# A change to a kernel

A Trainium2 kernel in Tile. Each change is traced through the code before it is run; then its result is given, and at the end why.

## The inputs

From the reference program:

~~~python
D_MODEL = 1024
BATCH = 1
SEQ = 1024
DEPTH = 1
DEC_BATCH = 8
DEC_SEQ = 4
PAST_LEN = 4096
PAGE_SIZE = 128
HEAD_DIM = 64
A_HEADS = 8
A_KV_HEADS = 2
A_WINDOW = 128
B_GROUPS = ((128, 1), (512, 4), (2048, 16))
B_HEADS_PER_GROUP = 4
B_HEADS = 3 * B_HEADS_PER_GROUP
D_FF = 4 * D_MODEL
CONV_W = 3
BLOCK = 128
RMS_EPS = 1e-6
NEG_INF = -1e30
QA = A_HEADS * HEAD_DIM
KVA = A_KV_HEADS * HEAD_DIM
QB = B_HEADS * HEAD_DIM
B_OUT = B_HEADS_PER_GROUP * HEAD_DIM
IN_SPLITS = (QA, KVA, KVA, QB, QB, QB, D_MODEL, D_MODEL)
IN_COLS = QA + 2 * KVA + 3 * QB + 2 * D_MODEL
kernel_name = "hybrid_swa_sink_dilated_convffn_step"
F32 = jnp.float32
_drawn_inputs = setup_inputs
def setup_inputs(seed: int = 0) -> dict:
    key = jax.random.key(seed)
    ks = jax.random.split(key, 24)
    nrm = lambda k, shape, scale: jax.random.normal(k, shape, F32) * scale
    bh = B_HEADS_PER_GROUP
    return {
        "x_prompt": nrm(ks[0], (BATCH, SEQ, D_MODEL), 1.0),
        "x_sample": nrm(ks[1], (DEC_BATCH, DEC_SEQ, D_MODEL), 1.0),
        "cache_a_kv": nrm(ks[2], (DEPTH, DEC_BATCH, min(A_WINDOW, PAST_LEN), 2, A_KV_HEADS, HEAD_DIM), 1.0),
        "cache_b1_kv": nrm(ks[3], (DEPTH, DEC_BATCH, min(B_GROUPS[0][0], PAST_LEN), 2, bh, HEAD_DIM), 1.0),
        "cache_b2_kv": nrm(ks[4], (DEPTH, DEC_BATCH, min(B_GROUPS[1][0], PAST_LEN), 2, bh, HEAD_DIM), 1.0),
        "cache_b3_kv": nrm(ks[5], (DEPTH, DEC_BATCH, min(B_GROUPS[2][0], PAST_LEN), 2, bh, HEAD_DIM), 1.0),
        "state_conv": nrm(ks[6], (DEPTH, DEC_BATCH, CONV_W - 1, D_FF), 1.0),
        "w_in": nrm(ks[7], (DEPTH, D_MODEL, IN_COLS), D_MODEL ** -0.5),
        "sinks_a": nrm(ks[8], (DEPTH, A_HEADS), 0.5),
        "w_branch_a": nrm(ks[9], (DEPTH, QA, D_MODEL), QA ** -0.5),
        "w_branch_b": nrm(ks[10], (DEPTH, B_OUT, D_MODEL), B_OUT ** -0.5),
        "w_out": nrm(ks[11], (DEPTH, D_MODEL, D_MODEL), D_MODEL ** -0.5),
        "norm_mix_pre": 1.0 + nrm(ks[12], (DEPTH, D_MODEL), 0.05),
        "norm_mix_post": 1.0 + nrm(ks[13], (DEPTH, D_MODEL), 0.05),
        "norm_ffn_pre": 1.0 + nrm(ks[14], (DEPTH, D_MODEL), 0.05),
        "norm_ffn_post": 1.0 + nrm(ks[15], (DEPTH, D_MODEL), 0.05),
        "w_up": nrm(ks[16], (DEPTH, D_MODEL, 2 * D_FF), D_MODEL ** -0.5),
        "conv_w": nrm(ks[17], (DEPTH, CONV_W, D_FF), CONV_W ** -0.5),
        "conv_b": nrm(ks[18], (DEPTH, D_FF), 0.02),
        "w_down": nrm(ks[19], (DEPTH, D_FF, D_MODEL), D_FF ** -0.5),
    }
def setup_inputs(seed=0):
    import zlib
    import numpy as np
    out = dict(_drawn_inputs(seed))
    spreads = {}
    factors = {'conv_b': 4.753}
    for name, (base, spread) in spreads.items():
        noise = np.random.default_rng([zlib.crc32(name.encode()), seed]).standard_normal(out[name].shape)
        drawn = base * np.exp(spread * noise) if base else spread * noise
        out[name] = __import__('jax').numpy.asarray(drawn.astype(out[name].dtype))
    for name, factor in factors.items():
        out[name] = (out[name] * factor).astype(out[name].dtype)
    return out
~~~

## The kernel

This version passes the check below. Parts that the changes do not touch are left out, as marked.

~~~python
from collections import deque
from contextlib import ExitStack
import numpy as np
import concourse.bass as bass
import concourse.tile as tile
from concourse import mybir
from concourse._compat import with_exitstack
F32 = mybir.dt.float32
F32R = mybir.dt.float32r
AF = mybir.ActivationFunctionType
OP = mybir.AluOpType
AX = mybir.AxisListType
PSUM = bass.MemoryType.PSUM
D = 1024
SEQ = 1024
NS = 32
T = SEQ + NS
CH = 352
NCH = 3
KT = D // 128
FT = 32
BIG = 1e30
EPS = 1e-6
GROUPS = ((128, 1), (512, 4), (2048, 16))
def natural(t, g, pos):
    if g < 2:
        return t[:, pos:pos + 128]
    if g == 2:
        r, i = divmod(pos, 256)
        return t[:, 0:SEQ].rearrange("p (i r) -> p r i", r=4)[:, r, i:i + 128]
    s = pos // 64
    return t[:, 0:SEQ].rearrange("p (j s) -> p s j", s=16)[:, s:s + 2, :]
def split(t, g, pos):
    return t.rearrange("p (s j) -> p s j", s=2) if g == 3 else t
@with_exitstack
def trunk(ctx, tc, a):
    nc = tc.nc
    pe, act, dve, pool, sp = nc.tensor, nc.scalar, nc.vector, nc.gpsimd, nc.sync
    ctx.enter_context(tc.manual_schedule())
    const = ctx.enter_context(tc.tile_pool(name="const", bufs=1))
    wpool = ctx.enter_context(tc.tile_pool(name="wpool", bufs=1))
    cpool = ctx.enter_context(tc.tile_pool(name="cpool", bufs=1))
    tpool = ctx.enter_context(tc.tile_pool(name="tpool", bufs=1))
    spool = ctx.enter_context(tc.tile_pool(name="spool", bufs=1))
    psum = ctx.enter_context(tc.tile_pool(name="psum", bufs=8, space=PSUM))
    dram = ctx.enter_context(tc.tile_pool(name="dram", bufs=1, space=bass.MemoryType.DRAM))
    def T_(name, dt=F32, n=T):
        return tpool.tile([128, n], dt, name=name, tag="T", bufs=17, padded_shape=[128, 1074])
    def bank(name="bank", dt=F32):
        return psum.tile([128, 512], dt, name=name, tag="bank")
    def C_(name):
        return cpool.tile([128, KT, CH], F32R, name=name, tag="C", bufs=6)
    ident = const.tile([128, 128], F32, name="ident")
    gfp = const.tile([128, KT], F32, name="gfp")
    small = {}
    def tiny(name, n=1, bufs=4):
        return spool.tile([128, n], F32, name=name, tag=f"tiny_{name}", bufs=bufs, padded_shape=[128, max(n, 3)])
    def as32(ap):
        return ap.bitcast(F32)
    def w_load(src, n=1024):
        raw = wpool.tile([128, n], F32, name="raw", tag="raw", bufs=2, padded_shape=[128, 1024])
        sp.dma_start(raw, src)
        return raw
    def w_split(raw, tiles=None, eng=None):
        n = raw.shape[1]
        if tiles is None:
            h = wpool.tile([128, n], F32R, name="wh", tag="W", bufs=6, padded_shape=[128, 1024])
            l = wpool.tile([128, n], F32R, name="wl", tag="W", bufs=6, padded_shape=[128, 1024])
        else:
            h, l = tiles
        act.copy(h, raw)
        (eng or pool).tensor_tensor(l, raw, as32(h), op=OP.subtract)
        return h, l
    class Stream:
        def __init__(self, units, eng):
            self.units, self.eng = units, eng
            self.raw, self.hl = {}, {}
        def load(self, i):
            if i < len(self.units) and i not in self.raw:
                src, n, mk = self.units[i]
                self.raw[i] = w_load(src, n)
        def cut(self, i, eng=None):
            if i < len(self.units) and i not in self.hl:
                self.load(i)
                mk = self.units[i][2]
                self.hl[i] = w_split(self.raw[i], mk() if mk else None, eng or self.eng)
                self.load(i + 1)
                self.load(i + 2)
        def get(self, i):
            self.cut(i)
            return self.hl[i]
    def rstd_of(ssq, rows):
        n = ssq.shape[1]
        v, s, r, t = (tiny(x, n, 2) for x in "vsrt")
        p = slice(rows[0], rows[1])
        dve.tensor_scalar(v[p], ssq[p], 1.0 / D, EPS, op0=OP.mult, op1=OP.add)
        act.activation(s[p], v[p], AF.Sqrt)
        dve.reciprocal(r[p], s[p])
        dve.tensor_tensor(t[p], r[p], r[p], op=OP.mult)
        dve.tensor_tensor(t[p], t[p], v[p], op=OP.mult)
        dve.tensor_scalar(t[p], t[p], -0.5, 1.5, op0=OP.mult, op1=OP.add)
        dve.tensor_tensor(r[p], r[p], t[p], op=OP.mult)
        return r
    def row(name):
        g = T_("row_" + name, n=D)
        src = a[name]
        sp.dma_start(g, bass.AP(tensor=src.tensor, offset=src.offset, ap=[[0, 128], [1, D]]))
        return g
    def to_features(xn, rows, hh, hl, c0):
        r0, r1 = rows
        n = r1 - r0
        for half in range(2):
            p = bank("tr")
            pv = p.rearrange("p (k t) -> p k t", k=4)
            for k in range(4):
                kk = 4 * half + k
                pe.transpose(pv[:, k, :n], xn[r0:r1, kk * 128:(kk + 1) * 128], ident[r0:r1, r0:r1])
            oh = hh[:, 4 * half:4 * half + 4, c0:c0 + n]
            ol = hl[:, 4 * half:4 * half + 4, c0:c0 + n]
            act.copy(oh, pv[:, :, :n])
            dve.tensor_tensor(ol, pv[:, :, :n], as32(oh), op=OP.subtract)
    hT = [(C_("hh"), C_("hl")) for _ in range(NCH)]
    xs = {}
    def load_x(c):
        for i in range(3):
            n = 96 if i == 2 else 128
            t0 = c * CH + i * 128
            x = xs[c, i] = T_("x", n=D)
            sp.dma_start(x[:n], a["x"][t0:t0 + n])
    ssqs = {}
    def first_square(c, i):
        n = 96 if i == 2 else 128
        if i == 0:
            ssqs[c] = tiny("ssq", 3, 2)
            dve.memset(ssqs[c], 1.0)
        scr = T_("scr", n=D)
        act.activation(scr[:n], xs[c, i][:n], AF.Square, accum_out=ssqs[c][:n, i:i + 1])
        if i == 2:
            ssqs[c] = rstd_of(ssqs[c], (0, 128))
    def first_scale(c, i, gain):
        n = 96 if i == 2 else 128
        x = xs[c, i]
        dve.scalar_tensor_tensor(x[:n], x[:n], ssqs[c][:n, i:i + 1], gain[:n], op0=OP.mult, op1=OP.mult)
    def first_turn(c, i):
        n = 96 if i == 2 else 128
        to_features(xs.pop((c, i)), (0, n), *hT[c], i * 128)
    def product(ps, terms, mid=None, late=False):
        mm = []
        for wh, wl, xh, xl in terms:
            mm += [(wh, xh), (wl, xh), (wh, xl)]
        if late:
            mm = mm[0::3] + mm[1::3] + mm[2::3]
        for i, (w, x) in enumerate(mm):
            if mid is not None and i == len(mm) // 2:
                mid()
            pe.matmul(ps, lhsT=w, rhs=x, start=(i == 0), stop=(i == len(mm) - 1))
    def unit_terms(hl, xh, xl, nk=KT, k0=0):
        h, l = (t.rearrange("p (k c) -> p k c", c=128) for t in hl)
        return [(h[:, k0 + k], l[:, k0 + k], xh[:, k], xl[:, k]) for k in range(nk)]
    p1 = ExitStack()
    w1 = p1.enter_context(tc.tile_pool(name="w1", bufs=1))
    cfgs = [("a", 0, 0)] + [("b", g, hp) for g in (3, 2, 1) for hp in range(2)]
    order = []
    for kind, g, hp in cfgs:
        if kind == "a":
            order += [(5, "v", kind, g, hp), (4, "k", kind, g, hp)] + [(j, "q", kind, 0, j) for j in range(4)]
        else:
            o = (g - 1) * 2 + hp
            order += [(18 + o, "v", kind, g, hp), (12 + o, "k", kind, g, hp), (6 + o, "q", kind, g, hp)]
    units = [(a["w_in"][ct], 1024, None) for ct, *_ in order]
    tab_order = [(kind, g, hp) for _, what, kind, g, hp in order if what == "q"]
    ab_of = {}
    seq2 = []
    def add2(kind, j):
        seq2.append((kind, j))
        units.append((a["w_in"][24 + j] if kind == "ga" else a["w_in"][32 + j], 1024, None)
                     if kind != "y" else (a["w_ab"][j], 768, None))
    for j in (0, 1):
        add2("ga", j)
        add2("gb", j)
    for x in (("y", 0), ("ga", 2), ("y", 1), ("gb", 2), ("ga", 3), ("gb", 3)):
        add2(*x)
    for j in range(2, KT):
        add2("y", j)
        if j + 3 < KT:
            add2("ga", j + 2)
            add2("gb", j + 2)
    add2("ga", KT - 1)
    add2("gb", KT - 1)
    ws = Stream(units, dve)
    nsink = const.tile([128, 8], F32, name="nsink")
    psink = const.tile([128, 8], F32, name="psink")
    sink_s = const.tile([128, 4], F32, name="sink_s")
    sk = a["sinks"]
    def load_sinks():
        sp.dma_start(psink, bass.AP(tensor=sk.tensor, offset=sk.offset, ap=[[0, 128], [1, 8]]))
        for i in range(2):
            for h in range(4):
                sp.dma_start(sink_s[32 * h:32 * h + 32, i:i + 1],
                             bass.AP(tensor=sk.tensor, offset=sk.offset + 4 * i + h, ap=[[0, 32], [1, 1]]))
        dve.tensor_scalar(nsink, psink, -1.0, None, op0=OP.mult)
        dve.tensor_scalar(sink_s[:, 2:4], sink_s[:, 0:2], -1.0, None, op0=OP.mult)
    qkv_s = dram.tile([48, NS, 64], F32, name="qkv_s")
    o_a = [None] * 4
    run = [None, None]
    def perm_cols(dst, g, c):
        n = CH if c < 2 else CH - NS
        t0 = c * CH
        if g < 2:
            return dst[:, t0:t0 + n], (lambda s: s[:, 0:n])
        d = 4 if g == 2 else 16
        v = dst[:, 0:SEQ].rearrange("p (r i) -> p r i", r=d)[:, :, t0 // d:(t0 + n) // d]
        return v, (lambda s: s[:, 0:n].rearrange("p (i r) -> p r i", r=d))
    flip = [0]
    def evac(dst, src, scale=None, eng=None):
        flip[0] = (flip[0] + 1) % 3
        if eng == "act" or (eng is None and flip[0]):
            act.activation(dst, src, AF.Copy, scale=1.0 if scale is None else scale)
        elif scale is None:
            dve.tensor_copy(dst, src)
        else:
            dve.tensor_scalar(dst, src, scale, None, op0=OP.mult)
    def store_prompt(t, g, hp, kv):
        if g == 0:
            sp.dma_start(a["p_a"][kv], t[:, 896:1024])
        elif g == 1:
            sp.dma_start(a["p_1"][hp, kv], t[:, 896:1024])
        elif g == 2:
            sp.dma_start(a["p_2"][hp, kv].rearrange("p (r i) -> p r i", r=4),
                           t[:, 0:SEQ].rearrange("p (r i) -> p r i", r=4)[:, :, 128:256])
        else:
            sp.dma_start(a["p_3"][hp, kv], t[:, 0:SEQ])
    def store_sample(ct, kind, what, g, hp, st):
        p = bank("trs")
        pe.transpose(p[:NS, :128], st, ident)
        r = w1.tile([NS, 128], F32, name="srow", tag="srow", bufs=1)
        act.copy(r, p[:NS, :128])
        act.dma_start(qkv_s[2 * ct:2 * ct + 2].rearrange("h t d -> t h d"), r.rearrange("t (h d) -> t h d", h=2))
        if what != "q":
            o = a[("s_a", "s_1", "s_2", "s_3")[g]]
            win = o.shape[1]
            kv = 0 if what == "k" else 1
            act.dma_start(o[:, win - 4:win, kv, hp * 128:(hp + 1) * 128], r)
    def v_tokens(vT):
        vt = T_("vtok", n=SEQ)
        for half in range(2):
            p = bank("trv")
            for i in range(4):
                o = (4 * half + i) * 128
                pe.transpose(p[:, i * 128:(i + 1) * 128], vT[:, o:o + 128], ident)
            evac(vt[:, half * 512:(half + 1) * 512], p)
        return vt
# ... lines 253 to 255 left out
    def slot(g, i):
        return (i % 2) * 4 + i // 2 if g == 2 else i
    def stat_ap(t, g, s=0):
        if g == 3:
            return bass.AP(tensor=t.tensor, offset=t.offset + 4 * s, ap=[[64, 64], [8, 8], [1, 4]])
        ap = [[16, 128], [2048, 2], [1, 16]] if g == 2 else [[4, 128], [512, 8], [1, 4]]
        return bass.AP(tensor=t.tensor, offset=t.offset, ap=ap)
    def store_stat(g, hp, t):
        d = stats[g, hp] = dram.tile([SEQ, 4], F32, name=f"stat{g}{hp}")
        if g == 3:
            for s in range(2):
                sp.dma_start(stat_ap(d, 3, s), t[64 * s:64 * s + 64])
        else:
            sp.dma_start(stat_ap(d, 2), t.rearrange("p (e r) x -> p e (r x)", e=2))
    def load_stat(g, hp):
        if g == 3:
            return
        d = stats[g + 1, hp]
        t = past[hp] = w1.tile([128, 8, 4], F32, name="past", tag="past", bufs=2)
        sp.dma_start(t.rearrange("p (e r) x -> p e (r x)", e=2) if g == 2 else t, stat_ap(d, g))
    def attention(n, kind, g, hp, q, k, vt):
# ... lines 277 to 296 left out
        if kind == "b":
            had = past.pop(hp, None)
            if g > 1:
                out = w1.tile([128, 8, 4], F32, name="stat", tag="stat", bufs=2)
        def scores(i):
            s = st[i] = dict(kb=blocks[i])
            nk = 128 * len(blocks[i])
            S = [bank("S") for _ in range(2)]
# ... lines 305 to 310 left out
            P = s["P"] = w1.tile([128, 2, nk], F32, name="P", tag="P", bufs=3, padded_shape=[128, 2, 256])
# ... lines 312 to 333 left out
        def scale(i):
# ... lines 335 to 343 left out
            if old is not None:
# ... lines 345 to 353 left out
                wb = s["wb"] = w1.tile([128, 2, 64], F32, name="wb", tag="wb", bufs=2)
# ... lines 355 to 357 left out
        def turn(i):
            s = st[i]
            m = len(s["kb"])
            PT = bank("PT")
            for h in range(2):
                for j in range(m):
                    o = (h * m + j) * 128
                    pe.transpose(PT[:, o:o + 128], s["P"][:, h, j * 128:(j + 1) * 128], ident)
            yield 0.22 * m
            n = 256 * m
            PTs = s["PTs"] = w1.tile([128, n], F32, name="PTs", tag="PTs", bufs=2, padded_shape=[128, 512])
            act.copy(PTs, PT[:, :n])
        def values(i):
            s = st[i]
            m = len(s["kb"])
            O = s["O"] = bank("O")
# ... lines 374 to 396 left out
    flying = []
    waiting = deque()
    RANK = (2, 0, 1, 3)
    def attention_step():
        cost = 0.0
        if not waiting and nexts:
            waiting.extend(attention(*nexts.popleft()))
        if waiting:
            i, stages = waiting.popleft()
            flying.append([i, stages, 0])
        parts = []
# ... lines 408 to 414 left out
        for _, p in sorted(parts, key=lambda z: z[0]):
# ... lines 416 to 420 left out
    def load_tab(n):
        if n < len(tab_order) and n not in tabs:
            kind, g, hp = tab_order[n]
            tabs[n] = tab = w1.tile([128, 2, 256], F32, name="tab", tag="tab", bufs=2)
            w = 128 if g == 3 else 256
            ti = hp if kind == "a" else 4 + (g - 1) * 2 + hp
            sp.dma_start(tab[:, :, :w], a["tab_p"][ti, :, :, :w])
    SO = {}
    def sample_group(si, cts, g):
        KC = 8
        qs = w1.tile([128, 64], F32, name="qs", tag="qs", bufs=2)
        kn = w1.tile([128, 2, 4, 64], F32, name="kn", tag="kn", bufs=1)
        base, d0 = qkv_s.tensor, qkv_s.offset
        HS = NS * 64
        sp.dma_start(qs, bass.AP(tensor=base, offset=d0 + cts[0][0] * HS, ap=[[cts[0][1] * HS, 4], [64, NS], [1, 64]]))
# ... lines 436 to 444 left out
        tab = w1.tile([128, 132], F32, name="stab", tag="stab", bufs=1)
        sp.dma_start(tab, a["tab_s"][si])
        S = w1.tile([128, 132], F32, name="sS", tag="sS", bufs=1)
        NC = 128 // KC
        tiles = {}
        def load(x, i):
            t = w1.tile([128, KC, 64], F32, name="kv", tag="kv", bufs=6)
            sp.dma_start(t, a["kv_s"][si, x, :, i * KC:(i + 1) * KC])
            tiles[x, i] = t
        for i in range(4):
            load(0, i)
        for _ in range(5):
# ... lines 457 to 481 left out
        o = const.tile([128, 64], F32, name=f"so{si}", tag=f"so{si}")
# ... lines 483 to 486 left out
        def gather(t):
            part = w1.tile([128, 64], F32, name="part", tag="part", bufs=2)
            dve.tensor_reduce(part, t.rearrange("p k d -> p d k"), axis=AX.X, op=OP.add)
            dve.tensor_tensor(o, o, part, op=OP.add)
# ... lines 491 to 502 left out
    sa = const.tile([128, 2, 64], F32, name="sa")
    sb = const.tile([128, 2, 64], F32, name="sb")
    def cut_tile(src, name, n=T):
        h, l = T_(name + "h", F32R), T_(name + "l", F32R)
        act.copy(h[:, 0:n], src[:, 0:n])
        dve.tensor_tensor(l[:, 0:n], src[:, 0:n], as32(h[:, 0:n]), op=OP.subtract)
        return h, l
# ... lines 510 to 569 left out
    copies = deque(copies)
    def copy_rows():
        if copies:
            o, s = copies.popleft()
            sp.dma_start(o, s)
# ... lines 575 to 577 left out
    OA, OB = [], []
    credit = [0.0, 0.0]
    def beat(us, ratio=1.0, ratio2=1.4):
        credit[0] = min(credit[0] + us * ratio, us)
        if credit[0] > 0 and (flying or waiting or nexts):
            credit[0] -= attention_step()
        elif ends and not (flying or waiting or nexts):
            ends.popleft()()
        credit[1] = min(credit[1] + us * ratio2, 2 * us)
        while aux2 and credit[1] > 0:
            try:
                credit[1] -= next(aux2[0])
            except StopIteration:
                aux2.popleft()
# ... lines 592 to 595 left out
    g0 = row("g_mix_pre")
    sp.dma_start(ident, a["ident"])
    ws.load(0)
    ws.load(1)
    load_x(1)
    for i in range(3):
        first_square(0, i)
    pool.tensor_tensor(xs[0, 1], xs[0, 1], g0, op=OP.mult)
    ws.cut(0, pool)
    first_scale(0, 0, g0)
    first_scale(0, 2, g0)
# ... lines 607 to 609 left out
    first_turn(0, 2)
    ws.cut(1, pool)
    for i in range(3):
        first_square(1, i)
    load_x(2)
    norms = deque()
    for x in range(12):
        norms.append([])
        c, y = divmod(x, 6)
        if y < 2:
            norms[-1] += [lambda c=c, i=i: first_scale(c + 1, i, g0) for i in ((0, 1), (2,))[y]]
# ... lines 621 to 626 left out
    DT = 12 * 0.1495
    def finish_unit(ct, what, kind, g, hp, dst, stt):
        h_ = 0 if kind == "a" else hp
        store_sample(ct, kind, what, g, h_, stt)
        if what != "q":
            store_prompt(dst, g, h_, 0 if what == "k" else 1)
# ... lines 633 to 636 left out
        else:
            nexts.append((hp if kind == "a" else 10 - 2 * g + hp, kind, g, hp, dst, kvq["k"], kvq["v"]))
            if kind == "a" and hp == 3:
                for i in range(2):
                    aux2.append(sample_group(i, ((i, 2), (8 + i, 0), (10 + i, 0)), 0))
                aux2.append(sample_a())
            elif kind == "b" and hp == 1:
                o = 4 * (g - 1)
                aux2.append(sample_group(1 + g, ((12 + o, 1), (24 + o, 1), (36 + o, 1)), g))
                if g == 1:
                    aux2.append(sample_b())
    later = deque()
    def next_norm():
        for step in norms.popleft() if norms else ():
            step()
    sched = [(u, c) for c in range(NCH) for u in range(3)]
    sched += [(u, c) for u in range(3, len(order)) for c in range(NCH)]
    live = {}
    for n, (u, c) in enumerate(sched):
        ct, what, kind, g, hp = order[u]
        hl = ws.get(u)
        if c == 0:
            live[u] = (T_(what + "T", n=SEQ), w1.tile([128, NS], F32, name="stt", tag="stt", bufs=3))
        dst, stt = live[u]
        ps = bank("dense")
        pc = ps[:, 0:CH]
        product(pc, unit_terms(hl, *hT[c]), (lambda: beat(DT)) if n > 5 else next_norm, n < 6 and u == 0)
        d, sh = perm_cols(dst, g, c)
        sc = -0.125 if what == "q" else None
        evac(d, sh(pc), sc)
        if c == 2:
            evac(stt, pc[:, CH - NS:CH], sc)
        if n < 6:
            next_norm()
        if n == 0:
            ws.cut(2, pool)
        if n == 7 or (n >= 9 and c == 0):
            ws.cut(3 if n == 7 else u + 1)
            if u >= 3:
                ws.cut(u + 2)
        while later:
            later.popleft()()
        beat(DT)
        if n % 6 == 5:
            copy_rows()
        if c == 2:
            later.append(lambda z=(ct, what, kind, g, hp, dst, stt): finish_unit(*z))
    u0 = len(order)
    sig = {}
    mixed = None
    mpool = None
    def end_branch(hp):
        OB.append(cut_tile(run[hp], "ob", SEQ))
        run[hp] = None
    ends += [lambda: end_branch(0), lambda: end_branch(1)]
    raw_sig = deque()
    def end_sig():
        k = raw_sig.popleft()
        act.activation(sig[k], sig[k], AF.Sigmoid)
    wo = {}
    def wo_next():
        if len(wo) < KT:
            k = (len(wo) + 3) % KT
            tl = (T_("woh", F32R, D), T_("wol", F32R, D)) if k > 2 else None
            wo[k] = w_split(w_load(a["w_out"][k]), tl, dve)
    visits = [(n, range(NCH)) for n in range(len(seq2))]
    i = seq2.index(("y", 0))
    assert seq2[i:i + 3] == [("y", 0), ("ga", 2), ("y", 1)]
    visits[i:i + 3] = [(i, (0, 1)), (i + 1, range(NCH)), (i + 2, (0, 1)), (i, (2,)), (i + 2, (2,))]
    fed = u0 + 1
    for n, cols in visits:
        kind, j = seq2[n]
        hl = ws.get(u0 + n)
        while later:
            later.popleft()()
        if kind == "y" and j < 2:
            while flying or waiting or nexts or ends or (2 in cols and aux2):
                beat(1.0)
            while raw_sig:
                end_sig()
            if j:
                due.append(True)
            if j == 0 and 2 in cols:
                p1.close()
                mpool = ctx.enter_context(tc.tile_pool(name="mpool", bufs=1))
                mixed = mpool.tile([128, KT, T], F32, name="mixed", tag="M")
        if kind != "y":
            sig[kind, j] = T_("sig")
        for c in cols:
            cs = slice(c * CH, (c + 1) * CH)
            if kind != "y":
                ps = bank("dense")[:, 0:CH]
                product(ps, unit_terms(hl, *hT[c]), lambda: beat(DT, ratio2=1.75))
                if c == 0:
                    raw = bool(flying or waiting or nexts)
                act.activation(sig[kind, j][:, cs], ps, AF.Copy if raw else AF.Sigmoid)
                if raw and c == 2:
                    raw_sig.append((kind, j))
                beat(DT, ratio2=1.75)
                if raw_sig and not (flying or waiting or nexts):
                    end_sig()
                if (kind, j, c) == ("ga", 2, 1):
                    due.append(True)
            else:
                h, l = (t.rearrange("p (k c) -> p k c", c=128) for t in hl)
                pa = bank("dense")[:, 0:CH]
                product(pa, [(h[:, k], l[:, k], OA[k][0][:, cs], OA[k][1][:, cs]) for k in range(4)])
                beat(DT, ratio2=1.75)
                pb = bank("dense")[:, 0:CH]
                product(pb, [(h[:, 4 + k], l[:, 4 + k], OB[k][0][:, cs], OB[k][1][:, cs]) for k in range(2)])
                beat(DT / 2, ratio2=1.75)
                if j == KT - 1:
                    m = mixed[:, j, cs]
                    if c == 0:
                        y7 = T_("y7")
                    act.copy(m, pa)
                    act.copy(y7[:, cs], pb)
                else:
                    sga, sgb = sig["ga", j][:, cs], sig["gb", j][:, cs]
                    dve.tensor_tensor(sga, pa, sga, op=OP.mult)
                    dve.tensor_tensor(sgb, pb, sgb, op=OP.mult)
                    if mixed is not None:
                        cs = slice(0 if len(cols) == 1 else c * CH, (c + 1) * CH)
                        pool.tensor_tensor(mixed[:, j, cs], sig["ga", j][:, cs], sig["gb", j][:, cs], op=OP.add)
            if kind == "gb" and j == KT - 1:
                m = mixed[:, j, cs]
                dve.tensor_tensor(m, m, sig["ga", j][:, cs], op=OP.mult)
                dve.tensor_tensor(y7[:, cs], y7[:, cs], sig["gb", j][:, cs], op=OP.mult)
                dve.tensor_tensor(m, m, y7[:, cs], op=OP.add)
            if c == cols[0] and (kind, j) != ("ga", 2) and (j, cols) != (0, (2,)):
                fed += 1
                ws.cut(fed)
            if n >= len(seq2) - 2:
                wo_next()
                if c == 1:
                    wo_next()
        if n % 2:
            copy_rows()
    x2d = dram.tile([T, D], F32, name="x2d")
    while len(wo) < KT:
        wo_next()
    gpost = row("g_mix_post")
    gpre = row("g_ffn_pre")
    h2 = []
    def token_tile(i):
        c, s = divmod(i, 3)
        return c * CH + (0, 128, 224)[s], (32 if s == 2 else 0)
    def cut_mixed(i):
        t0, _ = token_tile(i)
        h, l = T_("mh", F32R, D), T_("ml", F32R, D)
        h, l = (t.rearrange("p (k t) -> p k t", k=KT) for t in (h, l))
        src = mixed[:, :, t0:t0 + 128]
        act.copy(h, src)
        (pool if i else dve).tensor_tensor(l, src, as32(h), op=OP.subtract)
        return h, l
    def post(i, ps, x):
        t0, r0 = token_tile(i)
        c, s = divmod(i, 3)
        p = slice(r0, 128)
        sq = tiny("sq", 6, 2)
        junk = bank("junk")
        for half in range(2):
            act.activation(junk, ps[half], AF.Square, accum_out=sq[:, half:half + 1])
        ssq = tiny("ssq", 1, 2)
        dve.tensor_tensor(ssq, sq[:, 0:1], sq[:, 1:2], op=OP.add)
        r = rstd_of(ssq, (0, 128))
        for half in range(2):
            hs = slice(512 * half, 512 * half + 512)
            dve.scalar_tensor_tensor(ps[half], ps[half], r, gpost[:, hs], op0=OP.mult, op1=OP.mult)
        for half in range(2):
            hs = slice(512 * half, 512 * half + 512)
            dve.tensor_tensor(x[:, hs], x[:, hs], ps[half], op=OP.add)
        sp.dma_start(x2d[t0 + r0:t0 + 128], x[p])
        sq2 = tiny("sq", 6, 2)
        for half in range(2):
            act.activation(junk, x[:, 512 * half:512 * half + 512], AF.Square, accum_out=sq2[:, half:half + 1])
        ssq2 = tiny("ssq", 1, 2)
        dve.tensor_tensor(ssq2, sq2[:, 0:1], sq2[:, 1:2], op=OP.add)
        r2 = rstd_of(ssq2, (0, 128))
        dve.scalar_tensor_tensor(x, x, r2, gpre, op0=OP.mult, op1=OP.mult)
        yield
        if s == 0:
            h2.append((C_("h2h"), C_("h2l")))
        hh, hl = h2[c]
        c0 = s * 128
        n = 128 - r0
        qs = []
        for half in range(2):
            q = bank("tr3")
            qs.append(q.rearrange("p (k t) -> p k t", k=4))
            for k in range(4):
                kk = 4 * half + k
                pe.transpose(qs[half][:, k], x[:, kk * 128:(kk + 1) * 128], ident)
        for half in range(2):
            ks = slice(4 * half, 4 * half + 4)
            act.copy(hh[:, ks, c0:c0 + n], qs[half][:, :, r0:])
        for half in range(2):
            ks = slice(4 * half, 4 * half + 4)
            dve.tensor_tensor(hl[:, ks, c0:c0 + n], qs[half][:, :, r0:], as32(hh[:, ks, c0:c0 + n]), op=OP.subtract)
        yield
    up_units = []
    for f in range(FT):
        up_units.append((a["w_up"][f], 1024, None))
        up_units.append((a["w_up"][FT + f], 1024, None))
        up_units.append((a["w_down"][f], 1024, lambda: (T_("wdh", F32R, D), T_("wdl", F32R, D))))
    us = Stream(up_units, pool)
    mhl = cut_mixed(0)
    pend = deque()
    for i in range(9):
        t0, r0 = token_tile(i)
        x = T_("x3", n=D) if i % 3 == 2 else wpool.tile([128, D], F32, name="x3", tag="raw", bufs=2)
        sp.dma_start(x, a["x"][t0:t0 + 128])
        mh, ml = mhl
        if i + 1 < 9:
            mhl = cut_mixed(i + 1)
        ps = [bank("dense") for _ in range(2)]
        for n in range(KT):
            k = (n + 3) % KT if i == 0 else n
            h, l = wo[k]
            mm = [(mh, h, 0), (mh, h, 1), (mh, l, 0), (mh, l, 1), (ml, h, 0), (ml, h, 1)]
            for m, (s, w, half) in enumerate(mm):
                pe.matmul(ps[half], lhsT=s[:, k], rhs=w[:, 512 * half:512 * half + 512],
                          start=(n == 0 and m < 2), stop=(n == KT - 1 and m >= 4))
            if n == 4 and len(pend) > 1:
                next(pend.popleft())
        if i == 8:
            us.load(0)
            us.cut(0)
        pend.append(post(i, ps, x))
        next(pend[-1])
        copy_rows()
    cws = T_("cws", n=FT * 20)
    cw = cws[:, 0:FT * 4].rearrange("p (f x) -> p f x", x=4)
    sp.dma_start(cw, a["conv"])
    stc = cws[:, FT * 4:FT * 20].rearrange("p (f x) -> p f x", x=16)
    sp.dma_start(stc, a["state"])
    sp.dma_start(gfp, a["g_ffn_post"])
    ncv = T_("ncv", n=FT * 18).rearrange("p (f x) -> p f x", x=18)
    acc = mpool.tile([128, KT, T], F32, name="acc", tag="M")
    uhl = {}
    def down(f, ct, c):
        cs = slice(c * CH, (c + 1) * CH)
        uh, ul = uhl[f]
        wh, wl = us.hl[3 * f + 2]
        ws_ = slice(ct * 128, (ct + 1) * 128)
        ps = bank("dense")[:, 0:CH]
        product(ps, [(wh[:, ws_], wl[:, ws_], uh[:, cs], ul[:, cs])])
        if f == 0:
            act.copy(acc[:, ct, cs], ps)
        else:
            dve.tensor_tensor(acc[:, ct, cs], ps, acc[:, ct, cs], op=OP.add)
    todo = deque()
    for f in range(FT):
        at, cv = T_("a", n=1074), T_("cv", n=1072)
        us_ = T_("u")
        fr = at[:, 1026:1074].rearrange("p (b s) -> p b s", s=6)
        pool.memset(at[:, 0:2], 0.0)
        pool.tensor_copy(fr[:, :, 0:2], stc[:, f].rearrange("p (b s) -> p b s", s=2))
        for part in range(2):
            hl = us.get(3 * f + part)
            for c in range(NCH):
                cs = slice(c * CH, (c + 1) * CH)
                n = CH if c < 2 else CH - NS
                if pend and (f, part, c) in ((0, 0, 1), (0, 0, 2)):
                    next(pend.popleft())
                ps = bank("dense")[:, 0:CH]
                product(ps, unit_terms(hl, *h2[c]))
                if part == 0:
                    act.copy(at[:, 2 + c * CH:2 + c * CH + n], ps[:, :n])
                    if c == 2:
                        act.copy(fr[:, :, 2:6], ps[:, n:].rearrange("p (b s) -> p b s", s=4))
                        w = [cw[:, f, x:x + 1] for x in range(4)]
                        dve.tensor_scalar(cv, at[:, 0:1072], w[0], w[3], op0=OP.mult, op1=OP.add)
                        dve.scalar_tensor_tensor(cv, at[:, 1:1073], w[1], cv, op0=OP.mult, op1=OP.add)
                        dve.scalar_tensor_tensor(cv, at[:, 2:1074], w[2], cv, op0=OP.mult, op1=OP.add)
                        act.activation(cv, cv, AF.Gelu_apprx_tanh)
                        pool.tensor_copy(ncv[:, f, 0:2], at[:, 1024:1026])
                        pool.tensor_copy(ncv[:, f, 2:18].rearrange("p (b s) -> p b s", s=2), fr[:, :, 4:6])
                else:
                    dve.tensor_tensor(us_[:, c * CH:c * CH + n], ps[:, :n], cv[:, c * CH:c * CH + n], op=OP.mult)
                    if c == 2:
                        gs = cv[:, 1026:1072]
                        gs = bass.AP(tensor=gs.tensor, offset=gs.offset, ap=[list(gs.ap[0]), [6, 8], [1, 4]])
                        dve.tensor_tensor(us_[:, SEQ:T].rearrange("p (b s) -> p b s", s=4),
                                          ps[:, n:].rearrange("p (b s) -> p b s", s=4), gs, op=OP.mult)
                for _ in range(4):
                    if todo:
                        down(*todo.popleft())
                nxt = {(0, 0): 1, (0, 1): 2, (1, 0): 3}.get((part, c))
                if nxt:
                    us.cut(3 * f + nxt)
        uh, ul = T_("uh", F32R), T_("ul", F32R)
        act.copy(uh, us_)
        dve.tensor_tensor(ul, us_, as32(uh), op=OP.subtract)
        uhl[f] = (uh, ul)
        if f < FT - 2:
            todo += [(f, ct, c) for ct in range(KT) for c in range(NCH)]
        if f % 2:
            copy_rows()
        if f == FT - 2:
            sp.dma_start(a["ncv"][:, :f], ncv[:, :f])
    sp.dma_start(a["ncv"][:, FT - 2:], ncv[:, FT - 2:])
    while copies:
        copy_rows()
    ones = tiny("ones", 1, 1)
    dve.memset(ones, 1.0)
    xs4 = {}
    def load4(i):
        t0, r0 = token_tile(i)
        xs4[i] = T_("x4", n=D)
        sp.dma_start(xs4[i], x2d[t0:t0 + 128])
    def final(c, sqs):
        ss = bank("ss")
        for s in range(3):
            t0 = (0, 128, 224)[s]
            for n, sq in enumerate(sqs):
                pe.matmul(ss[:, s:s + 1], lhsT=sq[:, t0:t0 + 128], rhs=ones, start=(n == 0), stop=(n == len(sqs) - 1))
        r = rstd_of(ss[:, 0:3], (0, 128))
        yield
        for s in range(3):
            t0, r0 = token_tile(3 * c + s)
            x = xs4.pop(3 * c + s)
            for half in range(2):
                p = bank("fin")
                for k in range(4):
                    pe.transpose(p[:, k * 128:(k + 1) * 128], acc[:, 4 * half + k, t0:t0 + 128], ident)
                hs = slice(512 * half, 512 * half + 512)
                dve.scalar_tensor_tensor(x[:, hs], p, r[:, s:s + 1], x[:, hs], op0=OP.mult, op1=OP.add)
            sp.dma_start(a["y"][t0 + r0:t0 + 128], x[r0:])
            yield
    for i in range(3):
        load4(i)
    step = iter(())
    for c in range(NCH):
        cs = slice(c * CH, (c + 1) * CH)
        sqs = []
        for ct in range(KT):
            ws_ = slice(ct * 128, (ct + 1) * 128)
            ps = bank("dense")[:, 0:CH]
            product(ps, [(us.hl[3 * f + 2][0][:, ws_], us.hl[3 * f + 2][1][:, ws_], uhl[f][0][:, cs], uhl[f][1][:, cs])
                         for f in (FT - 2, FT - 1)])
            m = acc[:, ct, cs]
            dve.tensor_tensor(m, ps, m, op=OP.add)
            sq = wpool.tile([128, CH], F32, name="sq", tag="W", bufs=6, padded_shape=[128, 1024])
            act.activation(sq, m, AF.Square)
            act.activation(m, m, AF.Copy, scale=gfp[:, ct:ct + 1])
            if ct == 0 or ct == KT - 1:
                sqs.append(sq)
            else:
                pool.tensor_tensor(sqs[0], sqs[0], sq, op=OP.add)
            if ct in (2, 4, 5, 6):
                next(step, None)
        step = final(c, sqs)
        if c < NCH - 1:
            for i in range(3):
                load4(3 * c + 3 + i)
    for _ in step:
        pass
def _tables():
# ... lines 996 to 1003 left out
    def put(valid, d, slope):
        return np.where(valid, slope * d.astype(np.float32), big).astype(np.float32)
# ... lines 1006 to 1037 left out
def _layout(inp):
    f = {k: np.asarray(v) for k, v in inp.items()}
    cc = np.ascontiguousarray
    d = {}
    d["x"] = np.concatenate([f["x_prompt"].reshape(SEQ, D), f["x_sample"].reshape(NS, D)], axis=0)
    pair = [h for j in range(4) for h in (j, j + 4)]
    cols = np.concatenate([np.arange(64) + 64 * h for h in pair])
    w = f["w_in"][0]
    w = np.concatenate([w[:, cols], w[:, 512:]], axis=1)
    def units(m):
        kt = m.shape[0] // 128
        return cc(m.reshape(kt, 128, -1, 128).transpose(2, 1, 0, 3)).reshape(-1, 128, kt * 128)
    d["w_in"] = units(w)
    d["w_ab"] = units(np.concatenate([f["w_branch_a"][0][cols], f["w_branch_b"][0]], axis=0))
    d["w_out"] = f["w_out"][0].reshape(KT, 128, D)
    d["w_up"] = units(f["w_up"][0])
    d["w_down"] = f["w_down"][0].reshape(FT, 128, D)
    d["g_mix_pre"] = f["norm_mix_pre"][0]
    d["g_mix_post"] = f["norm_mix_post"][0]
    d["g_ffn_pre"] = f["norm_ffn_pre"][0]
    d["g_ffn_post"] = cc(f["norm_ffn_post"][0].reshape(KT, 128).T)
    d["sinks"] = f["sinks_a"][0]
    conv = np.concatenate([f["conv_w"][0], f["conv_b"]], axis=0)
# ... lines 1061 to 1079 left out
_OUTS = {
    "y": (T, D), "p_a": (2, 128, 128), "p_1": (2, 2, 128, 128), "p_2": (2, 2, 128, 512), "p_3": (2, 2, 128, 1024),
    "s_a": (8, 128, 2, 128), "s_1": (8, 128, 2, 256), "s_2": (8, 512, 2, 256), "s_3": (8, 2048, 2, 256),
    "ncv": (128, FT, 18),
}
def build(nc, d):
    a = {}
    for n, v in d.items():
        a[n] = nc.dram_tensor(f"in_{n}", v.shape, mybir.dt.from_np(v.dtype), kind="ExternalInput").ap()
    for n, s in _OUTS.items():
        a[n] = nc.dram_tensor(f"out_{n}", s, F32, kind="ExternalOutput").ap()
    with tile.TileContext(nc) as tc:
        trunk(tc, a)
# ... lines 1093 to 1112 left out
def kernel(**inputs):
    import concourse.bacc as _bacc
    from concourse.bass_utils import run_bass_kernel_spmd as _run
    d = _layout(inputs)
    nc = _bacc.Bacc("TRN2", target_bir_lowering=False, num_devices=1)
    build(nc, d)
    r = _run(nc, [{f"in_{n}": v for n, v in d.items()}], core_ids=[0])
    return _returned({n: r.results[0][f"out_{n}"] for n in _OUTS})
~~~

## The check

Each version is built for the chip and then run in the instruction-level simulator with its race detector on. The run must end, and the outputs must be finite and agree with the reference within bounds. A version can fail by a data race, a semaphore race, a deadlock, NaN or inf, wrong values, a read of memory that it has not written, or a refusal by the build. The simulator fills memory that was never written with NaN and refuses most reads of bytes that still belong to an earlier tile. Tile gives a tile its slot at its first write; tiles of one tag take their slots in the order in which the code first writes them, while other ready work may be reordered; a deadlock over slots is found when the kernel is built. The race detector takes semaphore waits and drains, with what follows from them, as order. Queue order serves between TensorE's matmuls and transposes, except in the row-tile case below; on another engine it does not order a compute instruction's write after an earlier compute instruction's read, whatever the distance. It also counts as data races, when nothing orders them, two engines on one PSUM bank and 32-partition quadrant, reads included; two matmuls from different row tiles of one tiling mode into one bank and quadrant; and two Pool instructions in which different Q7 cores both read or both write the same 16 partitions, the cores being counted from each operand's start partition. A wait on an engine's compute instruction covers its earlier compute instructions. Most reads of SBUF or PSUM bytes last written under another tensor's name are refused, padding included.

## Change 1, to the kernel above

~~~diff
--- before.py
+++ after.py
@@ -79,13 +79,14 @@
             if i < len(self.units) and i not in self.raw:
                 src, n, mk = self.units[i]
                 self.raw[i] = w_load(src, n)
-        def cut(self, i, eng=None):
+        def cut(self, i, eng=None, ahead=True):
             if i < len(self.units) and i not in self.hl:
                 self.load(i)
                 mk = self.units[i][2]
                 self.hl[i] = w_split(self.raw[i], mk() if mk else None, eng or self.eng)
-                self.load(i + 1)
-                self.load(i + 2)
+                if ahead:
+                    self.load(i + 1)
+                    self.load(i + 2)
         def get(self, i):
             self.cut(i)
             return self.hl[i]
@@ -699,6 +700,17 @@
             k = (len(wo) + 3) % KT
             tl = (T_("woh", F32R, D), T_("wol", F32R, D)) if k > 2 else None
             wo[k] = w_split(w_load(a["w_out"][k]), tl, dve)
+    def token_tile(i):
+        c, s = divmod(i, 3)
+        return c * CH + (0, 128, 224)[s], (32 if s == 2 else 0)
+    def cut_mixed(i):
+        t0, _ = token_tile(i)
+        h, l = T_("mh", F32R, D), T_("ml", F32R, D)
+        h, l = (t.rearrange("p (k t) -> p k t", k=KT) for t in (h, l))
+        src = mixed[:, :, t0:t0 + 128]
+        act.copy(h, src)
+        pool.tensor_tensor(l, src, as32(h), op=OP.subtract)
+        return h, l
     visits = [(n, range(NCH)) for n in range(len(seq2))]
     i = seq2.index(("y", 0))
     assert seq2[i:i + 3] == [("y", 0), ("ga", 2), ("y", 1)]
@@ -766,6 +778,8 @@
             if c == cols[0] and (kind, j) != ("ga", 2) and (j, cols) != (0, (2,)):
                 fed += 1
                 ws.cut(fed)
+            if (n, c) == (len(seq2) - 1, 1):
+                mhl = cut_mixed(0)
             if n >= len(seq2) - 2:
                 wo_next()
                 if c == 1:
@@ -778,17 +792,6 @@
     gpost = row("g_mix_post")
     gpre = row("g_ffn_pre")
     h2 = []
-    def token_tile(i):
-        c, s = divmod(i, 3)
-        return c * CH + (0, 128, 224)[s], (32 if s == 2 else 0)
-    def cut_mixed(i):
-        t0, _ = token_tile(i)
-        h, l = T_("mh", F32R, D), T_("ml", F32R, D)
-        h, l = (t.rearrange("p (k t) -> p k t", k=KT) for t in (h, l))
-        src = mixed[:, :, t0:t0 + 128]
-        act.copy(h, src)
-        (pool if i else dve).tensor_tensor(l, src, as32(h), op=OP.subtract)
-        return h, l
     def post(i, ps, x):
         t0, r0 = token_tile(i)
         c, s = divmod(i, 3)
@@ -806,7 +809,7 @@
         for half in range(2):
             hs = slice(512 * half, 512 * half + 512)
             dve.tensor_tensor(x[:, hs], x[:, hs], ps[half], op=OP.add)
-        sp.dma_start(x2d[t0 + r0:t0 + 128], x[p])
+        (act if i == 8 else sp).dma_start(x2d[t0 + r0:t0 + 128], x[p])
         sq2 = tiny("sq", 6, 2)
         for half in range(2):
             act.activation(junk, x[:, 512 * half:512 * half + 512], AF.Square, accum_out=sq2[:, half:half + 1])
@@ -840,12 +843,15 @@
         up_units.append((a["w_up"][FT + f], 1024, None))
         up_units.append((a["w_down"][f], 1024, lambda: (T_("wdh", F32R, D), T_("wdl", F32R, D))))
     us = Stream(up_units, pool)
-    mhl = cut_mixed(0)
     pend = deque()
+    def load3(i):
+        t0, _ = token_tile(i)
+        x = T_("x3", n=D) if i % 3 == 2 else wpool.tile([128, D], F32, name="x3", tag="raw", bufs=2)
+        sp.dma_start(x, a["x"][t0:t0 + 128])
+        return x
     for i in range(9):
         t0, r0 = token_tile(i)
-        x = T_("x3", n=D) if i % 3 == 2 else wpool.tile([128, D], F32, name="x3", tag="raw", bufs=2)
-        sp.dma_start(x, a["x"][t0:t0 + 128])
+        x = x8 if i == 8 else load3(i)
         mh, ml = mhl
         if i + 1 < 9:
             mhl = cut_mixed(i + 1)
@@ -857,14 +863,21 @@
             for m, (s, w, half) in enumerate(mm):
                 pe.matmul(ps[half], lhsT=s[:, k], rhs=w[:, 512 * half:512 * half + 512],
                           start=(n == 0 and m < 2), stop=(n == KT - 1 and m >= 4))
-            if n == 4 and len(pend) > 1:
-                next(pend.popleft())
-        if i == 8:
-            us.load(0)
-            us.cut(0)
+            if n == 4:
+                if i == 8:
+                    us.cut(0, None, False)
+                    us.load(1)
+                if len(pend) > 1:
+                    next(pend.popleft())
+        if i == 7:
+            x8 = load3(8)
+            us.raw[0] = T_("raw", n=D)
+            sp.dma_start(us.raw[0], us.units[0][0])
         pend.append(post(i, ps, x))
         next(pend[-1])
-        copy_rows()
+        if i < 7:
+            copy_rows()
+    us.load(2)
     cws = T_("cws", n=FT * 20)
     cw = cws[:, 0:FT * 4].rearrange("p (f x) -> p f x", x=4)
     sp.dma_start(cw, a["conv"])
@@ -892,39 +905,41 @@
         fr = at[:, 1026:1074].rearrange("p (b s) -> p b s", s=6)
         pool.memset(at[:, 0:2], 0.0)
         pool.tensor_copy(fr[:, :, 0:2], stc[:, f].rearrange("p (b s) -> p b s", s=2))
-        for part in range(2):
+        turns = [(p, c) for p in range(2) for c in range(NCH)]
+        if f == 0:
+            turns[2:4] = turns[3], turns[2]
+        for part, c in turns:
             hl = us.get(3 * f + part)
-            for c in range(NCH):
-                cs = slice(c * CH, (c + 1) * CH)
-                n = CH if c < 2 else CH - NS
-                if pend and (f, part, c) in ((0, 0, 1), (0, 0, 2)):
-                    next(pend.popleft())
-                ps = bank("dense")[:, 0:CH]
-                product(ps, unit_terms(hl, *h2[c]))
-                if part == 0:
-                    act.copy(at[:, 2 + c * CH:2 + c * CH + n], ps[:, :n])
-                    if c == 2:
-                        act.copy(fr[:, :, 2:6], ps[:, n:].rearrange("p (b s) -> p b s", s=4))
-                        w = [cw[:, f, x:x + 1] for x in range(4)]
-                        dve.tensor_scalar(cv, at[:, 0:1072], w[0], w[3], op0=OP.mult, op1=OP.add)
-                        dve.scalar_tensor_tensor(cv, at[:, 1:1073], w[1], cv, op0=OP.mult, op1=OP.add)
-                        dve.scalar_tensor_tensor(cv, at[:, 2:1074], w[2], cv, op0=OP.mult, op1=OP.add)
-                        act.activation(cv, cv, AF.Gelu_apprx_tanh)
-                        pool.tensor_copy(ncv[:, f, 0:2], at[:, 1024:1026])
-                        pool.tensor_copy(ncv[:, f, 2:18].rearrange("p (b s) -> p b s", s=2), fr[:, :, 4:6])
-                else:
-                    dve.tensor_tensor(us_[:, c * CH:c * CH + n], ps[:, :n], cv[:, c * CH:c * CH + n], op=OP.mult)
-                    if c == 2:
-                        gs = cv[:, 1026:1072]
-                        gs = bass.AP(tensor=gs.tensor, offset=gs.offset, ap=[list(gs.ap[0]), [6, 8], [1, 4]])
-                        dve.tensor_tensor(us_[:, SEQ:T].rearrange("p (b s) -> p b s", s=4),
-                                          ps[:, n:].rearrange("p (b s) -> p b s", s=4), gs, op=OP.mult)
-                for _ in range(4):
-                    if todo:
-                        down(*todo.popleft())
-                nxt = {(0, 0): 1, (0, 1): 2, (1, 0): 3}.get((part, c))
-                if nxt:
-                    us.cut(3 * f + nxt)
+            cs = slice(c * CH, (c + 1) * CH)
+            n = CH if c < 2 else CH - NS
+            if pend and (f, part, c) in ((0, 0, 1), (0, 0, 2)):
+                next(pend.popleft())
+            ps = bank("dense")[:, 0:CH]
+            product(ps, unit_terms(hl, *h2[c]))
+            if part == 0:
+                act.copy(at[:, 2 + c * CH:2 + c * CH + n], ps[:, :n])
+                if c == 2:
+                    act.copy(fr[:, :, 2:6], ps[:, n:].rearrange("p (b s) -> p b s", s=4))
+                    w = [cw[:, f, x:x + 1] for x in range(4)]
+                    dve.tensor_scalar(cv, at[:, 0:1072], w[0], w[3], op0=OP.mult, op1=OP.add)
+                    dve.scalar_tensor_tensor(cv, at[:, 1:1073], w[1], cv, op0=OP.mult, op1=OP.add)
+                    dve.scalar_tensor_tensor(cv, at[:, 2:1074], w[2], cv, op0=OP.mult, op1=OP.add)
+                    act.activation(cv, cv, AF.Gelu_apprx_tanh)
+                    pool.tensor_copy(ncv[:, f, 0:2], at[:, 1024:1026])
+                    pool.tensor_copy(ncv[:, f, 2:18].rearrange("p (b s) -> p b s", s=2), fr[:, :, 4:6])
+            else:
+                dve.tensor_tensor(us_[:, c * CH:c * CH + n], ps[:, :n], cv[:, c * CH:c * CH + n], op=OP.mult)
+                if c == 2:
+                    gs = cv[:, 1026:1072]
+                    gs = bass.AP(tensor=gs.tensor, offset=gs.offset, ap=[list(gs.ap[0]), [6, 8], [1, 4]])
+                    dve.tensor_tensor(us_[:, SEQ:T].rearrange("p (b s) -> p b s", s=4),
+                                      ps[:, n:].rearrange("p (b s) -> p b s", s=4), gs, op=OP.mult)
+            for _ in range(4):
+                if todo:
+                    down(*todo.popleft())
+            nxt = {(0, 0): 1, (0, 1): 2, (1, 0): 3}.get((part, c))
+            if nxt:
+                us.cut(3 * f + nxt)
         uh, ul = T_("uh", F32R), T_("ul", F32R)
         act.copy(uh, us_)
         dve.tensor_tensor(ul, us_, as32(uh), op=OP.subtract)
@@ -980,7 +995,7 @@
             sq = wpool.tile([128, CH], F32, name="sq", tag="W", bufs=6, padded_shape=[128, 1024])
             act.activation(sq, m, AF.Square)
             act.activation(m, m, AF.Copy, scale=gfp[:, ct:ct + 1])
-            if ct == 0 or ct == KT - 1:
+            if ct == 0 or ct >= KT - 1:
                 sqs.append(sq)
             else:
                 pool.tensor_tensor(sqs[0], sqs[0], sq, op=OP.add)
~~~

### Trace

1. The diff, hunk by hunk.
- `Stream.cut` gains `ahead`; with False it skips the two loads of tag "raw".
- `token_tile` and `cut_mixed` move up; the subtract is always on `pool` (tiles mh, ml, tag "T").
- `mhl = cut_mixed(0)` moves into the last visit, at c == 1; it reads `mixed[:, :, 0:128]`.
- The old definitions are removed.
- The `x2d` store of tile 8 is issued from `act`.
- `load3` is added; `x8` (tag "T") is loaded at i == 7.
- At i == 7 `us.raw[0]` becomes a "T" tile; at i == 8, n == 4 come `us.cut(0, None, False)` and `us.load(1)`; `copy_rows` runs only for i < 7; `us.load(2)` follows the loop.
- The FFN loop runs over `turns`; for f == 0 entries 2 and 3 are swapped. It touches `at`, `cv`, `us_`, banks "dense" and tags "W" and "raw".
- `ct == KT - 1` becomes `ct >= KT - 1`.

2. `ahead`: every other caller keeps the default True. The one call with False is followed by `us.load(1)` and later `us.load(2)`, so the same units are loaded. The last hunk: ct runs 0..7, so `>= 7` equals `== 7`.

3. Is `mixed[:, :, 0:128]` complete at the new `cut_mixed(0)`? `seq2` ends with ("y",7), ("ga",7), ("gb",7): the j loop adds ga/gb only up to j + 2 = 6, and the two trailing `add2` calls add 7. So n = len − 1 is ("gb",7). Columns 0:128 lie in chunk 0 (0:352). Row j = 7, chunk 0 is finished at c == 0 by `dve.tensor_tensor(m, m, y7[:, cs], op=OP.add)`, one trip before the call. Rows 2..6 are written by the pool add in their "y" visits. Rows 0 and 1 are written in the `(2,)` visits with `cs = slice(0, 1056)`. All precede the read in program order. The later write of `mixed[:, 7, 704:1056]` is disjoint.

4. Is the pool subtract legal for i = 0? `l`, `src` and `as32(h)` are all SBUF, start at partition 0 and cover 128 partitions, so each Q7 core stays on its own 16 partitions. No PSUM operand is involved. Two "T" tiles are now live slightly earlier. Live at that point among the printed lines: sig ga7, sig gb7, y7, mh, ml and up to 10 wo tiles (k = 3..7, two each), 15 of 17, with OA and OB last read in ("y",7). The lines that fill OA are left out. This fits on the printed count.

5. The `act` DMA of tile 8: a plain copy without cast, SBUF to DRAM. The Trainium skill, DMA: Bandwidth & Descriptors, states that ACT issues HWDGE DMAs as SP does. Its dependency on the DVE add into `x` and the later scale of `x` are dataflow edges on one tile. `load4(8)` reads `x2d[928:1056]`, written by tile 7 (832:960) and tile 8 (960:1056), both earlier in program order.

6. Slots of tag "raw" (2) and "T" in the i loop. x3 for i = 6 and i = 7 are raw tiles. post(6) reads x6 last in its transposes, released by `next(pend.popleft())` at i = 8, n = 4. `us.load(1)` is written just before that pop and needs x6's slot. It is an SP DMA, and the transposes run on PE and need nothing issued later on SP. `us.cut(0)` reads the "T" tile `us.raw[0]`, filled at i == 7, so it does not wait for a raw slot. Its "W" tiles: wo[0..2] hold all 6 slots, and wo[0] was last read at n = 0 of i = 8, so two are free by n = 4. `us.load(2)` needs x7's slot, freed when post(7) resumes at (0,0,1). The tile-8 store has left SP, and `cw`, `stc` behind it on SP are not needed by those transposes. `pool.tensor_copy(fr...)` waits for `stc`, but unit 0's split precedes it on pool. The pool split in `us.cut(1)` follows it; PE's (0,0) product needs only unit 0, then the pop frees x7. No cycle is found here. "T" at i = 7: 10 wo, gpost, gpre, mh7, ml7, mh8, ml8 make 16, x8 makes 17; x5 is freed by the pop at i = 7, n = 4. `us.raw[0]` is the eighteenth and waits for mh7/ml7, whose last matmuls are already written before it. That resolves.

7. `copy_rows` skipped at i = 7, 8: the remainder is drained by `if f % 2: copy_rows()` and `while copies: copy_rows()`. Every copy is still issued.

8. The new `turns`. The list is [(0,0),(0,1),(0,2),(1,0),(1,1),(1,2)]. For f = 0, `turns[2:4] = turns[3], turns[2]` gives [(0,0),(0,1),(1,0),(0,2),(1,1),(1,2)]. For f = 1, 16 and 31 the order is unchanged.

9. Who writes `cv` before its first read at f = 0? `cv = T_("cv", n=1072)` is a fresh tile. Its only writers sit under `if part == 0:` and `if c == 2:`, starting with `dve.tensor_scalar(cv, at[:, 0:1072], w[0], w[3], ...)`. By hand:
- (0,0): writes `at[:, 2:354]`.
- (0,1): writes `at[:, 354:706]`.
- (1,0): runs `dve.tensor_tensor(us_[:, 0:352], ps[:, :352], cv[:, 0:352], op=OP.mult)`.
- (0,2): first write of `cv`.
The body of the else branch has no special case for f == 0 and does not defer the multiply. So turn three reads `cv[:, 0:352]` with no earlier writer in program order. The conv write comes later and is ordered after that read as a write after read, so no schedule supplies the data. The tile has no slot before its first write; whichever "T" slot it maps to was used by earlier tiles, since 17 slots have cycled many times. The check refuses this multiply's read of bytes unwritten or last written under another name. Were it let through, `us_[:, 0:352]` would be garbage and would reach `acc` through `down(0, ct, 0)`. No printed line shows a build refusal of such a read, and the Trainium skill does not say.

10. The rest of f = 0. `h2[2]` is appended at i = 8, n = 4 (post(6), s == 0), completed by pops at (0,1) and (0,2), before its product at (0,2). `us.cut(3)` now comes at turn three and needs two "W" slots: units 0 and 1 hold four, unit 2 uses "T" tiles, and the wo tiles are released, so six suffice. Its `load(4)`, `load(5)` wait on raw slots freed by the splits.

11. Weighing. Steps 2 to 7 and 10 close on the printed lines; slot counts are tight but show no cycle. The fault of step 9 is certain on every schedule: the gate multiply of turn (1,0) at f = 0 reads `cv[:, 0:352]` before the conv writes it. A slot deadlock or a build refusal would come earlier but is only possible. The forecast is a failure by a read of memory that this tile has not written.

Verdict before the run: it reads memory that it has not written, or goes out of bounds (chance of passing: 2 in 100).

### Result

The version read memory that it had not written, or went out of bounds.

~~~text
RuntimeError: Attempt to read data for sbuf tensor cv_8987 (id: 1123) accessed memory that's potentially conflicting with
  - raw_8826 (line 48, id: 1088)
~~~

## Trying a fix

Step 9 found this: `cv_8987` (id 1123) is `cv`, read by turn (1,0) at f = 0. `raw_8826` (id 1088, line 48, in `T_`) is the "T" tile `us.raw[0]`. The swapped `turns` set it off; that multiply must follow the GELU, while its product may stay early.

~~~diff
--- before.py
+++ after.py
@@ -928,4 +928,8 @@
                     pool.tensor_copy(ncv[:, f, 0:2], at[:, 1024:1026])
                     pool.tensor_copy(ncv[:, f, 2:18].rearrange("p (b s) -> p b s", s=2), fr[:, :, 4:6])
+                    if f == 0:
+                        dve.tensor_tensor(us_[:, 0:CH], held, cv[:, 0:CH], op=OP.mult)
+            elif f == 0 and c == 0:
+                held = ps
             else:
                 dve.tensor_tensor(us_[:, c * CH:c * CH + n], ps[:, :n], cv[:, c * CH:c * CH + n], op=OP.mult)
~~~

The first read of `cv` by a gate multiply now follows the convolution and GELU in program order, and all of `us_` is still written before `uh`. The held bank spans two "tr3" banks and one "dense" bank, four of eight, and `todo` is empty. `us_` again takes its slot after `cv`, as before the change. A race or deadlock that the first error hid, in the moved loads or the early `cut_mixed(0)`, remains the smaller risk. Chance of passing: 88 in 100.

The patched version passed the check.

The pass confirms the cause and patch in the check; the patched version was not run on a chip. The patch cures the fault: the held product is multiplied after `cv` is written, and the swapped turns stay. It gives up no part of the change and only keeps one PSUM bank through turn (0,2). No other printed place shows this slip. The change's other hunks ran together, so none is proven alone.

## Why change 1 failed

The deciding rule comes from the check: most reads are refused when their bytes were last written under another tile's name. In the passing kernel the loop nest protected these lines, since `for part in range(2)` finished chunk 2 of part 0, with the convolution and GELU, before part 1 began.

The code settles that a chip is harmed too: stale bytes would multiply `ps` and reach `acc` through `uh`, `ul` and `down` (not run).

The trace in hindsight. The forecast was right, and step 9 decided it by the true cause. One detail of step 10 is false, without effect on the verdict: unit 4 is loaded by `us.cut(2)` at turn (0,1), so `load(4)` inside `us.cut(3)` does nothing and only `load(5)` is issued there. Step 4's count of 15 of 17 "T" tiles rested partly on left-out lines, those that fill OA. The result settles the doubts of steps 9 and 11: the build accepted the early read and found no slot deadlock, and the read was refused in the simulator. The patched version keeps the prefetches, the `act` store and the earlier `cut_mixed(0)`, and its pass bears out the conclusions of steps 3 to 7 for the check.

To carry over. When a change reorders the turns of a loop, list the new order for each special trip and check that every read of a freshly allocated tile comes after the writes that make the bytes it reads.
